# A change to a kernel

A Trainium2 kernel in raw Bass. Each change is traced through the code before it is run; then its result is given, and at the end why.

## The inputs

From the reference program:

~~~python
D_MODEL = 1024
BATCH = 1
SEQ = 512
DEPTH = 2
MLA_HEADS = 8
MLA_NOPE_DIM = 128
MLA_ROPE_DIM = 64
MLA_V_DIM = 128
MLA_Q_RANK = 384
MLA_KV_RANK = 256
ROPE_THETA = 10000.0
SWA_Q_HEADS = 16
SWA_KV_HEADS = 4
SWA_HEAD_DIM = 64
WINDOW = 128
REL_BUCKETS = 32
REL_MAX_DIST = 128
D_FF = 4 * D_MODEL
BLOCK = 128
LN_EPS = 1e-5
RMS_EPS = 1e-6
DEPTH_2 = 1
CHUNK = 64
Q_BLOCK = 128
EPS = 1e-6
MLSTM_HEADS = 4
MLSTM_HD = D_MODEL // MLSTM_HEADS
MLSTM_W = MLSTM_HEADS * MLSTM_HD
CONV_K = 4
DIFF_HEADS = 8
DIFF_HD = D_MODEL // (2 * DIFF_HEADS)
DIFF_W = DIFF_HEADS * 2 * DIFF_HD
RET_HEADS = 4
RET_HD = D_MODEL // RET_HEADS
RET_W = RET_HEADS * RET_HD
FFN_HIDDEN = -(-8 * D_MODEL // (3 * 256)) * 256
IN_SIZES = (MLSTM_W, MLSTM_W, MLSTM_W, MLSTM_W, MLSTM_HEADS, MLSTM_HEADS,
            DIFF_W, DIFF_W, DIFF_W,
            RET_W, RET_W, RET_W, RET_W,
            3 * D_MODEL)
N_IN = sum(IN_SIZES)
_drawn_inputs = setup_inputs
def setup_inputs(seed=0):
    out = dict(first_inputs(seed))
    for name, value in second_inputs(seed + 1).items():
        if name != "x":
            out[name + "_2"] = value
    return out
def setup_inputs(seed=0):
    import zlib
    import numpy as np
    out = dict(_drawn_inputs(seed))
    spreads = {}
    factors = {'mla_g_q': 8.0,
     'mla_g_kv': 8.0,
     'swa_sinks': 8.0,
     'rel_bias': 2.801,
     'diff_lambda_2': 4.661}
    for name, (base, spread) in spreads.items():
        noise = np.random.default_rng([zlib.crc32(name.encode()), seed]).standard_normal(out[name].shape)
        drawn = base * np.exp(spread * noise) if base else spread * noise
        out[name] = __import__('jax').numpy.asarray(drawn.astype(out[name].dtype))
    for name, factor in factors.items():
        out[name] = (out[name] * factor).astype(out[name].dtype)
    return out
~~~

## The kernel

This version passes the check below. Parts that the changes do not touch are left out, as marked.

~~~python
import numpy as np
from contextlib import ExitStack
P = 128
S = 512
T = S // P
D = 1024
KD = D // P
CH = 2048
MLA_HEADS, NOPE, ROPE, VDIM, QR, KVR = 8, 128, 64, 128, 384, 256
SWA_KV, SWA_DH, WINDOW, BUCKETS = 4, 64, 128, 32
SWA_G = 4
D_FF = 4 * D
# ... lines 13 to 18 left out
DIFF_SCALE = 64 ** -0.5
LAM_INIT = 0.2
PLAN = [
    ("xt", 0, 1, 2, 2, 0, 0),
    ("in", 4, 2, 2, 7, 1, 0),
# ... lines 24 to 31 stand in the diff
    ("pre", 0, 1, 2, 2, 0, 0),
    ("if", 1, 0, 2, 2, 0, 1),
    ("ml", 16, 16, 32, 8, 8, 8),
    ("mix0", 8, 4, 0, 0, 4, 0),
    ("ret", 16, 12, 32, 8, 8, 8),
# ... lines 37 to 44 left out
BASE, _at = {}, [0] * 6
for _name, *_n in PLAN:
    BASE[_name] = tuple(_at)
    _at = [a + b for a, b in zip(_at, _n)]
CHUNKS = _at[0]
def constants():
    f = np.float32
    i, j = np.arange(P)[:, None], np.arange(P)[None, :]
    half = ROPE // 2
    inv = (f(10000.0) ** (-np.arange(half, dtype=f) / f(half))).astype(f)
# ... lines 55 to 83 left out
class Tally:
    def __init__(self, sem):
        self.sem, self.base, self.k, self.i, self.per = sem, 0, 0, 0, 0
    def enter(self, i, per):
        self.base, self.k, self.i, self.per = self.base + self.k, 0, i, per
    def leave(self, n):
        assert self.k == self.per, (self.k, self.per)
        self.base, self.k, self.i, self.per = self.base + n * self.per, 0, 0, 0
    def value(self):
        return self.base + self.k + self.i * self.per
    def then(self, engine, instruction):
        self.k += 1
        instruction.then_inc(self.sem, 1)
        engine.wait_ge(self.sem, self.value())
def build(nc, a, out):
# ... lines 99 to 101 left out
    ALU, ACT, AX = mybir.AluOpType, mybir.ActivationFunctionType, mybir.AxisListType
    ds = bass.ds
    ctx = ExitStack()
    def sb(name, shape, dt=F32):
        return ctx.enter_context(nc.sbuf_tensor(name, shape, dt))
    def sem(name):
        return ctx.enter_context(nc.semaphore(name))
    X = sb("X", [P, T, D])
    Y = sb("Y", [P, T, D])
    XH, XL = sb("XH", [P, KD, S], F32R), sb("XL", [P, KD, S], F32R)
    YH, YL = sb("YH", [P, KD, S], F32R), sb("YL", [P, KD, S], F32R)
    RAW = [sb(f"RAW{s}", [P, CH]) for s in range(2)]
    WH = [sb(f"WH{s}", [P, CH], F32R) for s in range(2)]
    WL = [sb(f"WL{s}", [P, CH], F32R) for s in range(2)]
    GB = sb("GB", [P, 2, D])
    ident, identR = sb("ident", [P, P]), sb("identR", [P, P], F32R)
# ... lines 118 to 121 left out
    st = sb("st", [P, 256])
    xtmp = sb("xtmp", [P, 2, S])
    ar = sb("ar", [P, 10240])
    scr = nc.dram_tensor("toeplitz", (16, P, 3 * P), F32, kind="Internal").ap()
    A = [ctx.enter_context(nc.psum_tensor(f"A{t}", [P, S], F32)) for t in range(4)]
    B = [ctx.enter_context(nc.psum_tensor(f"B{m}", [P, S], F32)) for m in range(2)]
    C = [ctx.enter_context(nc.psum_tensor(f"C{m}", [P, S], F32)) for m in range(2)]
    def cut(at, *shape):
        n = int(np.prod(shape))
        assert at + n <= 10240
        v = ar[:, at:at + n]
        if len(shape) == 2:
            v = v.rearrange("p (a b) -> p a b", a=shape[0])
        if len(shape) == 3:
            v = v.rearrange("p (a b c) -> p a b c", a=shape[0], b=shape[1])
        return v
    def grid(t, k, n, at=0):
        return t[:, at:at + k * n].rearrange("p (k n) -> p k n", k=k)
    def f32(ap):
        return ap.bitcast(F32)
    def tok(t):
        return slice(t * P, (t + 1) * P)
# ... lines 144 to 149 left out
    hi_ready, lo_ready = sem("hi_ready"), sem("lo_ready")
    chunk_done = sem("chunk_done")
    tok_done = sem("tok_done")
    feat_done = sem("feat_done")
    a_free = [sem(f"a_free{t}") for t in range(4)]
    b_free = [sem(f"b_free{m}") for m in range(2)]
    c_free = [sem(f"c_free{m}") for m in range(2)]
# ... lines 157 to 163 left out
    def s_(name):
        if name not in stage_sems:
            stage_sems[name] = sem(name)
        return stage_sems[name]
    def slot(c):
        return c % 2
    def c_all_free(pe, n):
        pe.wait_ge(c_free[0], (n + 1) // 2)
        pe.wait_ge(c_free[1], n // 2)
# ... lines 173 to 180 left out
        _, ra, rb, n0, _, _ = BASE[phase]
        return eight_banks(ra + a, rb + b, n0, first)
    def wait_tok(e, t, g, c):
        if t < 3:
            e.wait_ge(tok_done, 3 * g + t + 1)
        else:
            e.wait_ge(chunk_done, c + 1)
    def wait_feat(e, m, f, c):
        if m == 0:
            e.wait_ge(feat_done, f + 1)
        else:
            e.wait_ge(chunk_done, c + 1)
    cosT, sinT = xtmp[:, 0, :], xtmp[:, 1, :]
    RELB, ONEHOT, WINDOW_T, HEADS_T = (ar[0:32, 4300:4316], ar[0:32, 4320:4704], ar[0:16, 4704:5088], Y[0:16, T - 1, 0:3 * P])
    CAUSAL_T, FUTURE_T, SINK_T, LAMB_T = cut(5500, P), cut(5628, P), cut(5760, 16), cut(5780, 4, 64)
    ROWS_T, LAMP_T = cut(4000, 2, P), cut(6040, 2, 64)
    M_QN, M_KN, M_QR, M_V = cut(0, 2, S), cut(1024, 2, S), cut(2048, S), cut(2560, T, 256)
# ... lines 198 to 206 stand in the diff
    L_H, L_O, L_M = cut(5128, T, 256), cut(6152, T, 256), cut(7176, S)
    L_PRE, L_ACC, DECAY = cut(7688, 2, 516), cut(8720, S), cut(7176, 4, S)
    F_V, F_Q, F_K, F_A = cut(0, T, D), cut(4096, 2, S), cut(5120, 2, S), cut(6144, 2, S)
    F_P = [cut(7168, 2, S), GB[:, 0, :].rearrange("p (e n) -> p e n", e=2)]
    F_PT, F_H, ALIBI = cut(8192, T, S), xtmp[:, 0, :], xtmp[:, 1, :]
    GATE = cut(5128, T, S)
    SQUARES = cut(4096, T, D)
    SILU_T, PROD_T = cut(0, 2, S), cut(1024, 2, S)
    SS, RS, MV, ST6, NMR = 0, 8, 16, 24, 72
    NM, SUM, RINV = 76, 84, 92
    W_MAX, W_NEG, W_SUM, W_ES, W_DEN, W_INV, NEGSINK, LAM = 100, 108, 116, 124, 132, 140, 148, 164
    NEGHALF, EPSILON = 168, 172
    U_COL, EM_COL, H_DEN, H_INV, H_SS, H_R, SLOPE = 192, 208, 224, 228, 232, 236, 240
    def stat(at, n=1):
        return st[:, at:at + n]
# ... lines 222 to 224 left out
    def _(sp):
        def load_x(t):
            sp.dma_start(X[:, t, :], a["x"][0, tok(t), :]).then_inc(x_in[t], 16)
        sp.dma_start(ident[:], a["c_ident"]).then_inc(ident_in, 16)
        def load(c, s, *pieces):
            if not isinstance(c, int) or c >= 2:
                sp.wait_ge(lo_ready, c - 1)
            for dst, src in pieces[:-1]:
                sp.dma_start(dst, src).then_inc(raw_more[s], 16)
            dst, src = pieces[-1]
            sp.dma_start(dst, src).then_inc(raw_in[s], 16)
        def rows(w):
            return w.rearrange("(k p) n -> p k n", p=P)
        def load_tokens(c0, w, halves=2):
# ... lines 239 to 255 left out
        for kh in range(2):
            g, w, r0 = grid(RAW[kh], 4, 512), w_in[:, 4 * kh:4 * kh + 4, :], QR + KVR
            half = ROPE // 2
# ... lines 259 to 263 left out
        c0 = BASE["pair"][0]
# ... lines 265 to 267 left out
        with sp.Fori(0, 4) as i:
            s = slot(c0)
            load(c0 + 2 * i, s, (grid(RAW[s], 2, 256), w_uv[:, :, ds(i * 256, 256)]))
            s = slot(c0 + 1)
            g, hw, half = grid(RAW[s], 3, 512), NOPE + ROPE, ROPE // 2
            load(c0 + 1 + 2 * i, s,
                 *[(g[:, :, 128 * h:128 * h + 128], w_uq[:, :, ds(i * (2 * hw) + hw * h, NOPE)]) for h in range(2)],
                 *[(g[:, :, 256 + 64 * h:256 + 64 * h + 64], w_uq[:, :, ds(i * (2 * hw) + hw * h + NOPE, ROPE)]) for h in range(2)],
                 *[(g[:, :, 384 + 64 * h + half * q:384 + 64 * h + half * q + half],
                    w_uq[:, :, ds(i * (2 * hw) + hw * h + NOPE + half * (1 - q), half)]) for h in range(2) for q in range(2)],
# ... lines 278 to 297 stand in the diff
        OFF = dict(mq=0, mk=D, mv=2 * D, mo=3 * D, gate_if=4 * D, dq=4 * D + 8, dk=5 * D + 8, dv=6 * D + 8,
                   rq=7 * D + 8, rk=8 * D + 8, rv=9 * D + 8, rg=10 * D + 8, gates=11 * D + 8)
        c0 = BASE["if"][0]
        load(c0, slot(c0), (grid(RAW[slot(c0)], 8, 256), w[:, :, OFF["gate_if"]:OFF["gate_if"] + 256]))
        def load_heads(c0, names):
            with sp.Fori(0, 4) as i:
                for j, name in enumerate(names):
                    s = slot(c0 + j)
                    load(c0 + j + 4 * i, s, (grid(RAW[s], 8, 256), w[:, :, ds(i * 256 + OFF[name], 256)]))
# ... lines 307 to 320 left out
        c0 = BASE["diff"][0]
# ... lines 322 to 327 left out
        c0, w_up, w_down = BASE["ffn"][0], rows(a["w_ffn_in_2"][0]), rows(a["w_ffn_out_2"][0])
# ... lines 329 to 345 left out
    def _(pe):
        def mm(dst, l, r, first, last):
            return nc.tensor.matmul(dst, l, r, start=first, stop=last)
        def mm3(dst, lh, ll, rh, rl, first, last):
            mm(dst, lh, rh, first, False)
            mm(dst, lh, rl, False, False)
            return mm(dst, ll, rh, False, last)
        def tokens(c, s, xh, xl, k0, nk, n, rnd, first=True, last=True, ready=None):
            pe.wait_ge(lo_ready, c + 1)
            wh, wl = grid(WH[s], nk, n), grid(WL[s], nk, n)
            for t in range(T):
                if first:
                    pe.wait_ge(a_free[t], rnd)
                for j in range(nk):
                    k = k0 + j
                    if ready and t == 0:
                        ready(k)
                    m = mm3(A[t][:, 0:n], xh[:, k, tok(t)], xl[:, k, tok(t)], wh[:, j, :], wl[:, j, :],
                            first and j == 0, last and j == nk - 1)
                if t == T - 1:
                    m.then_inc(chunk_done, 1)
                elif last:
                    m.then_inc(tok_done, 1)
        def tokens_full(c0, r0, xh, xl, ready=None):
# ... lines 370 to 373 left out
        def features(c, s, xh, xl, use, use1=None, ready=None):
            pe.wait_ge(lo_ready, c + 1)
            wh, wl = grid(WH[s], KD, 256), grid(WL[s], KD, 256)
            for m in range(2):
                pe.wait_ge(b_free[m], use1 if m and use1 is not None else use)
                for k in range(KD):
                    if ready and m == 0:
                        ready(k)
                    r = mm3(B[m][:], wh[:, k, tok(m)], wl[:, k, tok(m)], xh[:, k, :], xl[:, k, :], k == 0, k == KD - 1)
                r.then_inc(feat_done if m == 0 else chunk_done, 1)
# ... lines 384 to 402 left out
        def ready_of(name):
            banks = banks_of(name)
            def ready(k):
                _, free, n = banks[k]
                pe.wait_ge(free, n + 1)
            return ready
        pe.wait_ge(ident_in, 16)
        transposed_tiles("xt", X, lambda t: (x_in[t], 16))
        _, ra, rb, n0, _, _ = BASE["in"]
# ... lines 412 to 450 left out
        c0, ra, rb, n0, _, _ = BASE["pair"]
        pe.wait_ge(s_("kr_ready"), 1)
        with pe.Fori(0, 4) as i:
# ... lines 454 to 474 left out
            def with_position(h, q):
                n, rows = (q + 1) * P, slice(64 * h, 64 * h + 64)
# ... lines 477 to 485 left out
            for h in range(2):
                for q in range(T):
                    u = n0 + 4 * h + q
                    pe.wait_ge(c_free[u % 2], u // 2 + 4 * i)
# ... lines 490 to 494 left out
                for b in range(2):
                    pe.wait_ge(c_free[b], (n0 + 4 * h + 4 + 1 - b) // 2 + 4 * i)
# ... lines 497 to 505 left out
        transposed_tiles("ln0", Y, lambda t: (s_("ln0_g"), t + 1))
        def mlp(name, before):
            c0, ra, rb, _, _, _ = BASE[name]
            with pe.Fori(0, 4) as i:
                c = c0 + 8 * i
                for j in range(4):
                    features(c + j, slot(c0 + j), XH, XL, rb // 2 + 4 * i + j, None, None if j else ready_of(before))
                for h in range(2):
                    for kh in range(2):
                        j = 4 + 2 * h + kh
                        pe.wait_ge(s_(name + "_y"), 8 * i + 4 * kh + 4)
# ... lines 517 to 568 stand in the diff
        transposed_tiles("ln2", Y, lambda t: (s_("ln2_g"), t + 1))
        mlp("mlp1", "ln2")
        transposed_tiles("pre", Y, lambda t: (s_("pre_n"), t + 1))
        c0, _, rb, n0, _, _ = BASE["if"]
        s = slot(c0)
        pe.wait_ge(lo_ready, c0 + 1)
        wh, wl = grid(WH[s], KD, 256), grid(WL[s], KD, 256)
        for m in range(2):
            pe.wait_ge(b_free[m], rb // 2)
            for k in range(KD):
                cols = slice(4 * m, 4 * m + P)
# ... lines 580 to 582 left out
            r.then_inc(feat_done if m == 0 else chunk_done, 1)
        features(BASE["ml"][0], slot(BASE["ml"][0]), XH, XL, BASE["ml"][2] // 2)
        for m, src in enumerate((G_U, G_EM)):
            b = (n0 + m) % 2
            pe.wait_ge(c_free[b], (n0 + m) // 2)
# ... lines 588 to 591 left out
        def head_transposed(name, i, n0, src):
            pe.wait_ge(s_(name + "_h"), T * i + T)
            for m in range(2):
                b = (n0 + m) % 2
                pe.wait_ge(c_free[b], (n0 + m) // 2 + i)
# ... lines 597 to 618 left out
        c0, ra, rb, n0, _, _ = BASE["ml"]
# ... lines 620 to 658 left out
        c0, ra, rb, n0, _, _ = BASE["ret"]
# ... lines 660 to 675 left out
        c0, ra, rb, n0, _, _ = BASE["diff"]
# ... lines 677 to 758 left out
        c, ra, rb, _, _, _ = BASE["ffn"]
# ... lines 760 to 772 left out
    def _(act):
        def split(c, per=0, i=0, more=None):
            if c >= CHUNKS:
                return
            s = slot(c)
            act.wait_ge(raw_in[s], 16 * (c // 2 + 1) + i * (16 * (per // 2)))
            if more is not None:
                act.wait_ge(raw_more[s], more)
            if c >= 2:
                act.wait_ge(chunk_done, c - 1 + i * per)
            n = 4 * QR if c < 2 else CH
            nc.scalar.activation(WH[s][:, 0:n], RAW[s][:, 0:n], ACT.Copy).then_inc(hi_ready, 1)
        def copy(dst, src, scale=1.0):
            return nc.scalar.activation(dst, src, ACT.Copy, scale=scale)
        def hi_transposed(name, dst, g=None, b=None):
# ... lines 788 to 799 left out
        split(2, more=16 * 6)
        act.wait_ge(s_("st_zero"), 1)
        def latents(n, wait, at, width):
            for t in range(T):
                wait(t)
                nc.scalar.activation(C_N[:, t, at:at + width], A[t][:, 0:width], ACT.Square, scale=width ** -0.5,
                                     accum_out=stat(SS + 4 * n + t)).then_inc(s_("in_ss"), 1)
# ... lines 807 to 811 left out
        split(3, more=16 * 6)
# ... lines 813 to 822 left out
        c0, ra, rb, n0, g0, _ = BASE["pair"]
        def pair(i, ahead):
# ... lines 825 to 835 left out
            for h in range(2):
                for q in range(T):
                    n, at = (q + 1) * P, q * (q + 1) // 2 * P
                    act.wait_ge(s_("pair_m"), 8 * i + 4 * h + q + 1)
                    nc.scalar.activation(M_P[:, h, at:at + n], A[q][:, 0:n], ACT.Exp, bias=stat(NM + 4 * h + q),
                                         accum_out=stat(SUM + 4 * h + q)).then_inc(a_free[q], 1)
# ... lines 842 to 856 left out
        def splits(c0, n):
            for c in range(c0, c0 + n):
                split(c + 1)
        def normalize(name, t):
            act.wait_ge(s_(name + "_r"), t + 1)
            nc.scalar.activation(Y[:, t, :], Y[:, t, :], ACT.Identity, scale=stat(RS + t),
                                 bias=stat(NMR + t)).then_inc(s_(name + "_n"), 1)
# ... lines 864 to 867 left out
        def mlp(name):
            c0, _, _, _, _, f0 = BASE[name]
            with act.Fori(0, 4) as i:
                for j in range(4):
                    split(c0 + j + 1, 8, i)
                    for m in range(2):
                        if m == 0:
                            act.wait_ge(feat_done, f0 + j + 1 + i * 4)
                        else:
                            act.wait_ge(chunk_done, c0 + j + 1 + i * 8)
                        nc.scalar.activation(R_T[:, m, :], B[m][:], ACT.Relu).then_inc(b_free[m], 1)
                        act.wait_ge(s_(name + "_sq"), 8 * i + 2 * j + m + 1)
                        copy(YH[:, 2 * j + m, :], SQ_T[:, m, :]).then_inc(s_(name + "_hi"), 1)
                for j in range(4, 8):
                    split(c0 + j + 1, 8, i)
        mlp("mlp0")
# ... lines 884 to 923 stand in the diff
        mlp("mlp1")
        def mean_square(name, t):
            act.wait_ge(s_(name + "_x"), t + 1)
            nc.scalar.activation(Y[:, t, :], X[:, t, :], ACT.Square, scale=D ** -0.5,
                                 accum_out=stat(H_SS + t)).then_inc(s_(name + "_ss"), 1)
        def over_root(name, t):
            act.wait_ge(s_(name + "_r"), t + 1)
            copy(Y[:, t, :], X[:, t, :], stat(H_R + t)).then_inc(s_(name + "_n"), 1)
# ... lines 932 to 943 left out
        nc.scalar.activation(G_L, G_T, ACT.Exp, scale=-1.0).then_inc(s_("if_e"), 1)
        split(BASE["ml"][0] + 1)
        act.wait_ge(s_("if_e"), 1)
        nc.scalar.activation(G_L, G_L, ACT.Ln, bias=1.0).then_inc(s_("if_l"), 1)
        c0, ra, rb, n0, g0, f0 = BASE["ml"]
        def head_rms(name, i, inv):
            for t in range(T):
# ... lines 951 to 958 left out
                nc.scalar.activation(xtmp[:, t // 2, 256 * (t % 2):256 * (t % 2) + 256], L_H[:, t, :], ACT.Square, scale=256 ** -0.5,
                                     accum_out=stat(H_SS + t)).then_inc(s_(name + "_ss"), 1)
# ... lines 961 to 983 left out
        def mlstm_head(i, ahead):
# ... lines 985 to 990 left out
            for j in range(T):
                n = S - j * P
                act.wait_ge(s_("ml_w"), T * i + j + 1)
                nc.scalar.activation(L_A[:, j, 0:n], A[j][:, 0:n], ACT.Exp, scale=-1.0,
                                     bias=st[:, ds(i + (U_COL + 4 * j), 1)]).then_inc(a_free[j], 1)
# ... lines 996 to 1004 left out
        nc.scalar.activation(G_EM, G_EM, ACT.Exp, scale=-1.0).then_inc(s_("if_g"), 1)
# ... lines 1006 to 1011 left out
        def mix(name, split_to):
            c0, _, _, _, g0, _ = BASE[name]
# ... lines 1014 to 1023 left out
        c0, ra, rb, n0, g0, f0 = BASE["ret"]
# ... lines 1025 to 1046 left out
        c0, _, _, _, g0, _ = BASE["dv"]
# ... lines 1048 to 1053 left out
        c0, ra, rb, n0, _, f0 = BASE["diff"]
# ... lines 1055 to 1120 left out
        c0, ra, _, _, g0, _ = BASE["wout"]
# ... lines 1122 to 1134 left out
        c, ra, rb, _, _, f0 = BASE["ffn"]
# ... lines 1136 to 1159 left out
    def _(dve):
        step = Tally(dve_step)
        tt, stt, ts = nc.vector.tensor_tensor, nc.vector.scalar_tensor_tensor, nc.vector.tensor_scalar
        def then(x):
            step.then(dve, x)
        def split(c, per=0, i=0):
            if c >= CHUNKS:
                return
            s = slot(c)
            dve.wait_ge(hi_ready, c + 1 + i * per)
            n = 4 * QR if c < 2 else CH
            tt(WL[s][:, 0:n], RAW[s][:, 0:n], f32(WH[s][:, 0:n]), ALU.subtract).then_inc(lo_ready, 1)
# ... lines 1172 to 1200 left out
        _, _, rb, n0, _, _ = BASE["in"]
# ... lines 1202 to 1221 left out
        c0, ra, rb, n0, _, _ = BASE["pair"]
        def pair(i, ahead):
# ... lines 1224 to 1235 left out
            def row_max(h, q):
                dve.wait_ge(s_("pair_s"), 8 * i + 4 * h + q + 1)
                nc.vector.tensor_reduce(stat(NM + 4 * h + q), A[q][:, 0:(q + 1) * P], AX.X, ALU.max,
                                        negate=True).then_inc(s_("pair_m"), 1)
# ... lines 1240 to 1255 left out
            for h in range(2):
                dve.wait_ge(s_("pair_hi"), 2 * i + h + 1)
                tt(XL[:, ds(i * 2 + h, 1), :].rearrange("p a n -> p (a n)"), B[h][:],
                   f32(XH[:, ds(i * 2 + h, 1), :]).rearrange("p a n -> p (a n)"), ALU.subtract).then_inc(b_free[h], 1)
# ... lines 1260 to 1270 left out
        def gain(ln, n, t):
# ... lines 1272 to 1277 left out
            else:
                then(x)
                tt(X[:, t, :], Y[:, t, :], GB[:, 1, :], ALU.add).then_inc(s_("pre_x"), 1)
        def norm_steps(ln, n, t):
            moments(ln, t)
            if t >= 1:
                gain(ln, n, t - 1)
            if t == T - 1:
                gain(ln, n, t)
# ... lines 1287 to 1293 stand in the diff
                    wait_tok(dve, t, g0 + h, c0 + 2 * h + 1)
                    stt(Y[:, t, 512 * h:512 * h + 512], X[:, t, 512 * h:512 * h + 512], ALPHA, A[t][:], ALU.mult, ALU.add).then_inc(a_free[t], 1)
                    dve.wait_ge(a_free[t], ra + h + 1)
                    if h == 0:
                        half_moments(t, 0)
                    else:
                        norm_steps(ln, n, t)
        dve.wait_ge(s_("toeplitz_out"), 16)
        residual("wo0", "ln0", 0)
        lo_transposed("ln0", XH, XL, b=ln_b(0))
        def mlp(name, before, ln, n):
            c0, ra, rb, _, g0, f0 = BASE[name]
            for t in range(T):
                dve.wait_ge(s_(before + "_y"), t + 1)
            def group(i, last):
                for j in range(4):
                    split(c0 + j + 1, 8, i)
                    for m in range(2):
                        n8 = 8 * i + 2 * j + m
                        dve.wait_ge(b_free[m], rb // 2 + j + 1 + i * 4)
                        tt(SQ_T[:, m, :], R_T[:, m, :], R_T[:, m, :], ALU.mult).then_inc(s_(name + "_sq"), 1)
                        dve.wait_ge(s_(name + "_hi"), n8 + 1)
                        tt(YL[:, 2 * j + m, :], SQ_T[:, m, :], f32(YH[:, 2 * j + m, :]), ALU.subtract).then_inc(s_(name + "_y"), 1)
                for h in range(2):
                    split(c0 + 4 + 2 * h + 1, 8, i)
                    split(c0 + 4 + 2 * h + 2, 8, i)
                    for t in range(T):
                        if t < 3:
                            dve.wait_ge(tok_done, 3 * (g0 + h) + t + 1 + i * 6)
                        else:
                            dve.wait_ge(chunk_done, c0 + 6 + 2 * h + i * 8)
                        y = Y[:, t, 512 * h:512 * h + 512]
                        tt(y, y, A[t][:], ALU.add).then_inc(a_free[t], 1)
# ... lines 1327 to 1329 left out
                                half_moments(t, 0)
                            else:
                                norm_steps(ln, n, t)
            with dve.Fori(0, 3) as i:
                group(i, False)
# ... lines 1335 to 1394 stand in the diff
        mlp("mlp1", "ln2", "ln3", 3)
        lo_transposed("pre", XH, XL, g=NG0)
        c0, _, _, _, _, f0 = BASE["if"]
        split(c0 + 1)
        nc.vector.memset(L_PRE, 0.0).then_inc(s_("ml_zero"), 1)
        then(nc.vector.memset(G_0, 0.0))
        wait_feat(dve, 0, f0, c0)
        ts(G_I, B[0][:], GATEB[:, 0:1], None, ALU.add).then_inc(b_free[0], 1)
        wait_feat(dve, 1, f0, c0)
        ts(G_F, B[1][:], GATEB[:, 1:2], None, ALU.add).then_inc(b_free[1], 1)
        dve.wait_ge(b_free[1], BASE["if"][2] // 2 + 1)
        stt(G_T, G_F, -1.0, G_F, ALU.mult, ALU.max).then_inc(s_("if_abs"), 1)
# ... lines 1407 to 1413 left out
        tt(G_EM, G_B, G_M, ALU.add).then_inc(s_("if_m"), 1)
        def values_by_token(name, i):
            for t in range(T):
                dve.wait_ge(s_(name + "_r"), T * i + t + 1)
                stt(L_H[:, t, :], L_H[:, t, :], stat(H_R + t), L_O[:, t, :], ALU.mult, ALU.mult).then_inc(s_(name + "_h"), 1)
# ... lines 1419 to 1424 left out
        c0, ra, rb, n0, _, f0 = BASE["ml"]
# ... lines 1426 to 1472 left out
        def mix(name, n, split_to):
            c0, ra, _, _, g0, _ = BASE[name]
# ... lines 1475 to 1490 left out
        c0, ra, rb, n0, _, f0 = BASE["ret"]
# ... lines 1492 to 1517 left out
        c0 = BASE["dv"][0]
        for c in range(c0, c0 + 4):
            split(c + 1)
        c0, ra, rb, n0, _, f0 = BASE["diff"]
# ... lines 1522 to 1600 left out
        c0 = BASE["wout"][0]
# ... lines 1602 to 1612 left out
        c, ra, rb, _, g0, f0 = BASE["ffn"]
        use, done, silus = rb // 2, 0, 0
        for n, tiles in enumerate((8, 8, 6)):
# ... lines 1616 to 1628 left out
            c, f0, use, done = c + tiles, f0 + tiles, use + tiles, done + tiles
# ... lines 1630 to 1644 left out
    def _(pool):
        step = Tally(pool_step)
        tt, ts = nc.gpsimd.tensor_tensor, nc.gpsimd.tensor_scalar
        def then(x):
            step.then(pool, x)
# ... lines 1650 to 1655 left out
        for dst, src in (
                (CAUSAL_T, a["c_causal"]), (FUTURE_T, a["c_future"]),
                (cosT, a["c_cos"]), (sinT, a["c_sin"]), (RELB, a["rel_bias"]), (ONEHOT, a["c_onehot"]),
                (WINDOW_T, a["c_window"]), (stat(SLOPE, 8), a["c_slope"]),
                (SINK_T, a["swa_sinks"].broadcast_to([P, 16])),
                (LAMB_T.rearrange("p a n -> p (a n)"),
# ... lines 1662 to 1676 left out
        for at, n, m, src in vectors:
            pool.dma_start(ROWS_T[at:at + n, m, :], src).then_inc(rows_in, 16)
        def load_gb(*vs):
            for n, v in enumerate(vs):
                pool.dma_start(GB[:, n, :], flat(v).broadcast_to([P, D])).then_inc(gb_in, 16)
        load_gb(a["ln_mix_g"][0], a["ln_mix_b"][0])
        def over_root(dst, src, eps, signal):
            then(ts(stat(dst), stat(src), eps, None, ALU.add))
            tt(stat(dst), stat(dst), stat(NEGHALF), ALU.pow).then_inc(signal, 1)
# ... lines 1686 to 1690 left out
        pool.dma_start(scr, HEADS_T.unsqueeze(1).broadcast_to([16, P, 3 * P])).then_inc(s_("toeplitz_out"), 16)
        def layer_norm(ln, t):
# ... lines 1693 to 1695 left out
            ts(stat(NMR + t), stat(MV + 2 * t), stat(RS + t), -1.0, ALU.mult, ALU.mult).then_inc(s_(ln + "_r"), 1)
        def layer_norms(ln, ahead):
            for t in range(T):
                layer_norm(ln, t)
            for t in range(T):
                pool.wait_ge(s_(ln + "_g"), t + 1)
                x = tt(X[:, t, :], Y[:, t, :], GB[:, 1, :], ALU.add)
                if ahead:
                    then(x)
                else:
                    x.then_inc(s_(ln + "_x"), 1)
            if ahead:
                pool.wait_ge(s_(ln + "_t"), KD)
                for t in range(T):
# ... lines 1710 to 1738 stand in the diff
            if t < T:
                layer_norm("ln3", t)
            if t >= 2:
                pool.wait_ge(s_("pre_ss"), t - 1)
                over_root(H_R + t - 2, H_SS + t - 2, RMS_EPS, s_("pre_r"))
        def heads_rms(name):
            with pool.Fori(0, 4) as i:
                step.enter(i, T)
# ... lines 1747 to 1752 left out
        pool.wait_ge(chunk_done, BASE["mix0"][0] + 1)
# ... lines 1754 to 1770 left out
        ra = BASE["wout"][1]
# ... lines 1772 to 1795 left out
~~~

## The check

Each version is built for the chip and then run in the instruction-level simulator with its race detector on. The run must end, and the outputs must be finite and agree with the reference within bounds. A version can fail by a data race, a semaphore race, a deadlock, NaN or inf, wrong values, a read of memory that it has not written, or a refusal by the build. The simulator fills memory that was never written with NaN and refuses most reads of bytes that still belong to an earlier tile. The race detector takes semaphore waits and drains, with what follows from them, as order. Queue order serves between TensorE's matmuls and transposes, except in the row-tile case below; on another engine it does not order a compute instruction's write after an earlier compute instruction's read, whatever the distance. It also counts as data races, when nothing orders them, two engines on one PSUM bank and 32-partition quadrant, reads included; two matmuls from different row tiles of one tiling mode into one bank and quadrant; and two Pool instructions in which different Q7 cores both read or both write the same 16 partitions, the cores being counted from each operand's start partition. A wait on an engine's compute instruction covers its earlier compute instructions. Most reads of SBUF or PSUM bytes last written under another tensor's name are refused, padding included.

## Change 1, to the kernel above

~~~diff
--- before.py
+++ after.py
@@ -24,8 +24,7 @@
     ("pair", 8, 12, 32, 32, 4, 0),
     ("wo0", 4, 3, 2, 2, 2, 0),
     ("mlp0", 32, 9, 34, 2, 8, 16),
-    ("kv", 3, 1, 4, 0, 1, 2),
-    ("swa", 4, 8, 24, 32, 0, 4),
+    ("swa", 6, 9, 4, 32, 1, 5),
     ("ot", 0, 1, 2, 2, 0, 0),
     ("wo1", 4, 3, 2, 2, 2, 0),
     ("mlp1", 32, 8, 32, 0, 8, 16),
@@ -198,9 +197,8 @@
     M_P, M_PT, M_T, M_KR = cut(3584, 2, 1280), cut(6144, T, S), cut(8192, 2, S), cut(9216, S)
     C_N = cut(0, T, QR + KVR)
     R_T, SQ_T = cut(0, 2, S), cut(1024, 2, S)
-    W_K = [cut(9216, 2, S), xtmp[:]]
-    W_V, W_Q, W_KG = cut(0, T, 256), cut(1024, 2, 2, S), cut(3072, 2, S)
-    W_B, W_S, W_PT = cut(4096, 2, 4, 256), cut(6144, 2, 4, 256), cut(8192, 2, S)
+    W_V, W_Q, W_KG = cut(0, T, 256), cut(1024, 2, 2, S), cut(3072, SWA_KV, S)
+    W_B, W_S, W_PT = cut(5120, 2, 4, 256), cut(7168, 2, 4, 256), cut(9216, 2, S)
     G_I, G_F, G_T, G_L = cut(0, S), cut(512, S), cut(1024, S), cut(1536, S)
     G_B, G_U, G_EM, G_0, G_M = cut(2048, S), cut(2560, S), cut(3072, S), cut(3584, S), cut(9232, S)
     L_Q, L_K, L_V, L_A = cut(0, 2, S), cut(1024, 2, S), cut(2048, T, 258), cut(3080, T, S)
@@ -278,20 +276,10 @@
                  (grid(RAW[s], 2, 256, 1536), w_uk[:, :, ds(i * 256, 256)]))
         load_tokens(BASE["wo0"][0], a["mla_w_o"][0])
         load_mlp(BASE["mlp0"][0], a["mlp_w_up"][0], a["mlp_w_down"][0])
-        c0, w_kv = BASE["kv"][0], rows(a["kv_w_shared"])
-        s = slot(c0)
-        load(c0, s, (grid(RAW[s], 8, 256), w_kv[:, :, 0:256]))
-        s = slot(c0 + 1)
-        g = grid(RAW[s], 8, 256)
-        load(c0 + 1, s, *[(g[:, :, 128 * j + 64 * e:128 * j + 64 * e + 64],
-                           w_kv[:, :, 128 * j + 64 * (1 - e):128 * j + 64 * (1 - e) + 64]) for j in range(2) for e in range(2)])
-        s = slot(c0 + 2)
-        load(c0 + 2, s, (grid(RAW[s], 8, 256), w_kv[:, :, 256:512]))
-        c0 = BASE["swa"][0]
-        with sp.Fori(0, 2) as i:
-            for u in range(2):
-                s = slot(c0 + u)
-                load(c0 + u + 2 * i, s, (grid(RAW[s], 8, 256), rows(a["swa_w_q"][0])[:, :, ds(i * 512 + 256 * u, 256)]))
+        c0, w_kv, w_q = BASE["swa"][0], rows(a["kv_w_shared"]), rows(a["swa_w_q"][0])
+        for j, src in enumerate((w_kv[:, :, 0:256], w_q[:, :, 0:256], w_kv[:, :, 256:512],
+                                 w_q[:, :, 256:512], w_q[:, :, 512:768], w_q[:, :, 768:1024])):
+            load(c0 + j, slot(c0 + j), (grid(RAW[slot(c0 + j)], 8, 256), src))
         load_tokens(BASE["wo1"][0], a["swa_w_o"][0])
         load_mlp(BASE["mlp1"][0], a["mlp_w_up"][1], a["mlp_w_down"][1])
         w = rows(a["w_in_2"][0])
@@ -517,52 +505,76 @@
                         tokens(c + j, slot(c0 + j), YH, YL, 4 * kh, 4, 512, ra + 2 * i + h, kh == 0, kh == 1)
         mlp("mlp0", "ln0")
         transposed_tiles("ln1", Y, lambda t: (s_("ln1_g"), t + 1))
-        c0, ra, rb, _, _, _ = BASE["kv"]
-        for u in range(2):
-            features(c0 + u, slot(c0 + u), XH, XL, rb // 2 + u, None, None if u else ready_of("ln1"))
-        tokens(c0 + 2, slot(c0 + 2), XH, XL, 0, 8, 256, ra)
         c0, ra, rb, n0, _, _ = BASE["swa"]
-        for t in range(T):
-            pe.wait_ge(a_free[t], BASE["kv"][1] + 1)
-        with pe.Fori(0, 2) as i:
-            for u in range(2):
-                features(c0 + u + 2 * i, slot(c0 + u), XH, XL, rb // 2 + u + 2 * i)
-        with pe.Fori(0, 2) as i:
-            def block_scores(j):
-                u, n, bank = j // T, j % T, 2 * (j % 2)
-                w, k_at = (2 * P if n else P), max(n - 1, 0) * P
-                if n == 0:
-                    pe.wait_ge(s_("swa_k"), 2 * i + u + 1)
+        features(c0, slot(c0), XH, XL, rb // 2, None, ready_of("ln1"))
+        features(c0 + 1, slot(c0 + 1), XH, XL, rb // 2 + 1)
+        tokens(c0 + 2, slot(c0 + 2), XH, XL, 0, KD, 256, ra)
+        pe.wait_ge(s_("swa_k"), 1)
+        def query_part(p):
+            g, m, half = 1 + p // 4, p // 2 % 2, p % 2
+            c = c0 + 2 + g
+            wh, wl = grid(WH[slot(c)], KD, 256), grid(WL[slot(c)], KD, 256)
+            if p % 4 == 0:
+                pe.wait_ge(lo_ready, c + 1)
+            if p == 0:
+                pe.wait_ge(b_free[0], rb // 2 + 2)
+            elif half == 0:
+                pe.wait_ge(s_("swa_q"), p // 2)
+            for k in range(4 * half, 4 * half + 4):
+                r = mm3(B[0][:], wh[:, k, tok(m)], wl[:, k, tok(m)], XH[:, k, :], XL[:, k, :], k == 0, k == KD - 1)
+            if half:
+                r.then_inc(chunk_done if m else feat_done, 1)
+        def block_scores(j):
+            g, n, bank = j // T, j % T, 2 * (j % 2)
+            w, k_at = (2 * P if n else P), max(n - 1, 0) * P
+            if j == 0:
+                for m in range(2):
+                    pe.wait_ge(b_free[m], rb // 2 + 2)
+            elif n == 0:
+                pe.wait_ge(s_("swa_q"), 2 * g)
+            for e in range(2):
+                pe.wait_ge(a_free[bank + e], ra + 1 + j // 2)
+            for q in range(2):
                 for e in range(2):
-                    pe.wait_ge(a_free[bank + e], ra + j // 2 + 4 * i)
-                for q in range(2):
-                    for e in range(2):
-                        rows = slice(64 * e, 64 * e + 64)
-                        r = mm(A[bank + e][:, 256 * q:256 * q + w], W_Q[rows, u, q, tok(n)], W_KG[rows, u, k_at:k_at + w], True, True)
-                        if q == 1:
-                            r.then_inc(s_("swa_s"), 1)
-            block_scores(0)
-            block_scores(1)
-            for j in range(2 * T):
-                u, n, z = j // T, j % T, j % 2
-                pe.wait_ge(s_("swa_p"), 8 * i + j + 1)
-                for kb in range(2):
-                    pe.wait_ge(c_free[kb], (n0 + 1 - kb) // 2 + j + 8 * i)
-                    todo = [(h, kb) for h in range(4)] if n else [(2 * kb, 0), (2 * kb + 1, 0)]
-                    for x, (h, blk) in enumerate(todo):
-                        r = nc.tensor.transpose(C[kb][:, tok(x)], W_S[:, z, h, blk * P:blk * P + P], ident[:])
-                    r.then_inc(s_("swa_t"), 1)
-                if j + 2 < 2 * T:
-                    block_scores(j + 2)
-                for kb in range(2):
-                    pe.wait_ge(c_free[kb], (n0 + 1 - kb) // 2 + j + 1 + 8 * i)
-                pe.wait_ge(b_free[z], rb // 2 + 4 + j // 2 + 4 * i)
-                blocks = (0, 1) if n else (1,)
-                for h in range(4):
-                    for kb in blocks:
-                        r = mm(B[z][:, 64 * h:64 * h + 64], W_PT[:, kb, tok(h)],
-                               W_V[:, n - 1 + kb, ds(i * 128 + 64 * u, 64)], kb == blocks[0], kb == 1)
-                r.then_inc(s_("swa_o"), 1)
+                    rows = slice(64 * e, 64 * e + 64)
+                    r = mm(A[bank + e][:, 256 * q:256 * q + w], W_Q[rows, g % 2, q, tok(n)], W_KG[rows, g, k_at:k_at + w], True, True)
+                    if q == 1:
+                        r.then_inc(s_("swa_s"), 1)
+        def block_weights(j):
+            z = j % 2
+            pe.wait_ge(s_("swa_p"), j + 1)
+            for kb in range(2):
+                pe.wait_ge(c_free[kb], (n0 + 1 - kb) // 2 + j)
+                todo = [(h, kb) for h in range(4)] if j % T else [(2 * kb, 0), (2 * kb + 1, 0)]
+                for x, (h, blk) in enumerate(todo):
+                    r = nc.tensor.transpose(C[kb][:, tok(x)], W_S[:, z, h, blk * P:blk * P + P], ident[:])
+                r.then_inc(s_("swa_t"), 1)
+        def block_values(j):
+            g, n = j // T, j % T
+            for kb in range(2):
+                pe.wait_ge(c_free[kb], (n0 + 1 - kb) // 2 + j + 1)
+            if j == 0:
+                pe.wait_ge(b_free[1], rb // 2 + 2)
+            else:
+                pe.wait_ge(s_("swa_y"), j)
+            blocks = (0, 1) if n else (1,)
+            for h in range(4):
+                for kb in blocks:
+                    r = mm(B[1][:, 64 * h:64 * h + 64], W_PT[:, kb, tok(h)], W_V[:, n - 1 + kb, 64 * g:64 * g + 64],
+                           kb == blocks[0], kb == 1)
+            r.then_inc(s_("swa_o"), 1)
+        block_scores(0)
+        block_scores(1)
+        query_part(0)
+        query_part(1)
+        for j in range(SWA_KV * T):
+            block_weights(j)
+            if j + 2 < SWA_KV * T:
+                block_scores(j + 2)
+            if j + 2 < 12:
+                query_part(j + 2)
+            block_values(j)
+        pe.wait_ge(s_("swa_y"), SWA_KV * T)
         b_all_free(BASE["ot"][2])
         transposed("ot", Y)
         tokens_full(BASE["wo1"][0], BASE["wo1"][1], YH, YL, ready_of("ot"))
@@ -884,40 +896,44 @@
         for t in range(T):
             normalize("ln1", t)
         hi_transposed("ln1", XH, b=ln_b(1))
-        c0, _, _, _, g0, f0 = BASE["kv"]
-        for u in range(2):
-            split(c0 + u + 1, more=16 * 6 + 512 + 48 if u == 0 else None)
-            wait_feat(act, 0, f0 + u, c0 + u)
-            copy(W_K[u][:, 0, :], B[0][:]).then_inc(b_free[0], 1)
+        c0, _, _, _, g0, f0 = BASE["swa"]
+        split(c0 + 1)
+        for m in range(2):
+            wait_feat(act, m, f0, c0)
+            copy(W_KG[0:64, 2 * m, :], B[m][0:64, :])
+            copy(W_KG[64:128, 2 * m + 1, :], B[m][64:128, :]).then_inc(b_free[m], 1)
+        split(c0 + 2)
+        def query(g, m):
+            act.wait_ge(feat_done, f0 + 2 + g) if m == 0 else act.wait_ge(chunk_done, c0 + (2 if g == 0 else 3 + g))
+            return copy(W_Q[:, g % 2, m, :], B[0][:], SWA_DH ** -0.5)
+        query(0, 0).then_inc(b_free[0], 1)
         split(c0 + 3)
         for t in range(T):
             wait_tok(act, t, g0, c0 + 2)
             copy(W_V[:, t, :], A[t][:, 0:256]).then_inc(a_free[t], 1)
-        c0, ra, rb, n0, _, f0 = BASE["swa"]
-        act.wait_ge(s_("ln1_x"), T)
-        with act.Fori(0, 2) as i:
-            for u in range(2):
-                split(c0 + u + 1, 2, i)
-                act.wait_ge(feat_done, f0 + u + 1 + i * 2)
-                copy(Y[:, 0:2, ds(i * 512 + 256 * u, 256)], B[0][:].rearrange("p (a n) -> p a n", a=2),
-                     SWA_DH ** -0.5).then_inc(b_free[0], 1)
-        with act.Fori(0, 2) as i:
-            def block_exp(j):
-                w, z = (2 * P if j % T else P), j % 2
-                act.wait_ge(s_("swa_m"), 8 * i + j + 1)
-                for h in range(4):
-                    nc.scalar.activation(W_S[:, z, h, 0:w], W_S[:, z, h, 0:w], ACT.Exp, bias=stat(W_NEG + 4 * z + h),
-                                         accum_out=stat(W_SUM + 4 * z + h))
-                nc.scalar.activation(stat(W_ES + 4 * z, 4), stat(W_ES + 4 * z, 4), ACT.Exp).then_inc(s_("swa_p"), 1)
-            block_exp(0)
-            for j in range(2 * T):
-                act.wait_ge(s_("swa_t"), 16 * i + 2 * j + 1)
-                dst = W_PT[:, 0, :] if j % T else W_PT[:, 1, 0:256]
-                copy(dst, C[0][:, 0:512 if j % T else 256]).then_inc(c_free[0], 1)
-                if j + 1 < 2 * T:
-                    block_exp(j + 1)
+        def block_exp(j):
+            w, z = (2 * P if j % T else P), j % 2
+            act.wait_ge(s_("swa_m"), j + 1)
+            for h in range(4):
+                nc.scalar.activation(W_S[:, z, h, 0:w], W_S[:, z, h, 0:w], ACT.Exp, bias=stat(W_NEG + 4 * z + h),
+                                     accum_out=stat(W_SUM + 4 * z + h))
+            nc.scalar.activation(stat(W_ES + 4 * z, 4), stat(W_ES + 4 * z, 4), ACT.Exp).then_inc(s_("swa_p"), 1)
+        block_exp(0)
+        split(c0 + 4)
+        query(1, 0).then_inc(s_("swa_q"), 1)
+        for j in range(SWA_KV * T):
+            act.wait_ge(s_("swa_t"), 2 * j + 1)
+            dst = W_PT[:, 0, :] if j % T else W_PT[:, 1, 0:256]
+            copy(dst, C[0][:, 0:512 if j % T else 256]).then_inc(c_free[0], 1)
+            if j + 1 < SWA_KV * T:
+                block_exp(j + 1)
+            if j % 2 and j + 2 < 12:
+                g, m = 1 + (j + 2) // 4, (j + 2) // 2 % 2
+                query(g, m).then_inc(s_("swa_q"), 1)
+            if j in (2, 6, 10):
+                split(c0 + 5 + j // 4)
         hi_transposed("ot", YH)
-        splits(BASE["wo1"][0], 4)
+        splits(BASE["wo1"][0] + 1, 3)
         for t in range(T):
             normalize("ln2", t)
         hi_transposed("ln2", XH, b=ln_b(2))
@@ -1287,7 +1303,7 @@
         def residual(name, ln, n):
             c0, ra, _, _, g0, _ = BASE[name]
             for h in range(2):
-                if h or n:
+                if h or n % 2:
                     split(c0 + 2 * h + 1)
                 split(c0 + 2 * h + 2)
                 for t in range(T):
@@ -1335,60 +1351,58 @@
             group(3, True)
         mlp("mlp0", "ln0", "ln1", 1)
         lo_transposed("ln1", XH, XL, b=ln_b(1))
-        c0, _, _, _, _, f0 = BASE["kv"]
-        for u in range(2):
-            split(c0 + u + 1)
-            wait_feat(dve, 1, f0 + u, c0 + u)
-            nc.vector.tensor_copy(W_K[u][:, 1, :], B[1][:]).then_inc(b_free[1], 1)
+        c0, ra, rb, n0, _, f0 = BASE["swa"]
+        split(c0 + 1)
+        for m in range(2):
+            dve.wait_ge(b_free[m], rb // 2 + 1)
+            nc.vector.tensor_copy(W_KG[64:128, 2 * m, :], W_KG[0:64, 2 * m, :])
+            x = nc.vector.tensor_copy(W_KG[0:64, 2 * m + 1, :], W_KG[64:128, 2 * m + 1, :])
+        x.then_inc(s_("swa_k"), 1)
+        split(c0 + 2)
+        dve.wait_ge(chunk_done, c0 + 2)
+        ts(W_Q[:, 0, 1, :], B[1][:], SWA_DH ** -0.5, None, ALU.mult).then_inc(b_free[1], 1)
         split(c0 + 3)
-        c0, ra, rb, n0, _, f0 = BASE["swa"]
         dve.wait_ge(s_("ln1_x"), T)
-        with dve.Fori(0, 2) as i:
-            for u in range(2):
-                split(c0 + u + 1, 2, i)
-                dve.wait_ge(chunk_done, c0 + u + 1 + i * 2)
-                ts(Y[:, 2:4, ds(i * 512 + 256 * u, 256)], B[1][:].rearrange("p (a n) -> p a n", a=2), SWA_DH ** -0.5, None,
-                   ALU.mult).then_inc(b_free[1], 1)
-        with dve.Fori(0, 2) as i:
-            step.enter(i, 2 * T * 4)
-            def block_max(j):
-                u, n, z, bank = j // T, j % T, j % 2, 2 * (j % 2)
-                w = 2 * P if n else P
-                if n == 0:
-                    dve.wait_ge(s_("bias_in%d" % u), 32 * i + 32)
-                for e in range(2):
-                    dve.wait_ge(s_("swa_s"), 16 * i + 2 * j + e + 1)
-                    tt(W_S[:, z, 2 * e:2 * e + 2, 0:w],
-                       A[bank + e][:].rearrange("p (q n) -> p q n", q=2)[:, :, 0:w],
-                       W_B[:, u, 2 * e:2 * e + 2, 256 - w:256], ALU.add).then_inc(a_free[bank + e], 1)
-                for e in range(2):
-                    dve.wait_ge(a_free[bank + e], ra + j // 2 + 1 + 4 * i)
-                then(nc.vector.tensor_reduce(stat(W_MAX + 4 * z, 4), W_S[:, z, :, 0:w], AX.X, ALU.max, negate=True))
-                sink = st[:, ds(i * 8 + (NEGSINK + 4 * u), 4)]
-                then(tt(stat(W_NEG + 4 * z, 4), stat(W_MAX + 4 * z, 4), sink, ALU.min))
-                tt(stat(W_ES + 4 * z, 4), stat(W_NEG + 4 * z, 4), sink, ALU.subtract).then_inc(s_("swa_m"), 1)
-            def block_out(j):
-                u, n, z = j // T, j % T, j % 2
-                dve.wait_ge(s_("swa_o"), 8 * i + j + 1)
-                y = Y[:, n, ds(i * 512 + 256 * u, 256)].rearrange("p (q e d) -> p e q d", q=2, e=2)
-                inv = stat(W_INV + 4 * z, 4).rearrange("p (e q) -> p e q", e=2).unsqueeze(3).broadcast_to([P, 2, 2, 64])
-                tt(y, B[z][:, 0:256].rearrange("p (e q d) -> p e q d", e=2, q=2), inv, ALU.mult).then_inc(b_free[z], 1)
-            block_max(0)
-            block_max(1)
-            for j in range(2 * T):
-                z = j % 2
-                dve.wait_ge(s_("swa_p"), 8 * i + j + 1)
-                then(tt(stat(W_DEN + 4 * z, 4), stat(W_SUM + 4 * z, 4), stat(W_ES + 4 * z, 4), ALU.add))
-                then(nc.vector.reciprocal(stat(W_INV + 4 * z, 4), stat(W_DEN + 4 * z, 4)))
-                dve.wait_ge(s_("swa_t"), 16 * i + 2 * j + 2)
-                dst = W_PT[:, 1, :] if j % T else W_PT[:, 1, 256:512]
-                nc.vector.tensor_copy(dst, C[1][:, 0:512 if j % T else 256]).then_inc(c_free[1], 1)
-                if j >= 1:
-                    block_out(j - 1)
-                if j + 2 < 2 * T:
-                    block_max(j + 2)
-            block_out(2 * T - 1)
-        step.leave(2)
+        def block_max(j):
+            g, n, z, bank = j // T, j % T, j % 2, 2 * (j % 2)
+            w = 2 * P if n else P
+            if n == 0:
+                dve.wait_ge(s_("bias_in%d" % (g % 2)), 32 * (g // 2) + 32)
+            for e in range(2):
+                dve.wait_ge(s_("swa_s"), 2 * j + e + 1)
+                tt(W_S[:, z, 2 * e:2 * e + 2, 0:w],
+                   A[bank + e][:].rearrange("p (q n) -> p q n", q=2)[:, :, 0:w],
+                   W_B[:, g % 2, 2 * e:2 * e + 2, 256 - w:256], ALU.add).then_inc(a_free[bank + e], 1)
+            for e in range(2):
+                dve.wait_ge(a_free[bank + e], ra + 2 + j // 2)
+            then(nc.vector.tensor_reduce(stat(W_MAX + 4 * z, 4), W_S[:, z, :, 0:w], AX.X, ALU.max, negate=True))
+            sink = stat(NEGSINK + 4 * g, 4)
+            then(tt(stat(W_NEG + 4 * z, 4), stat(W_MAX + 4 * z, 4), sink, ALU.min))
+            tt(stat(W_ES + 4 * z, 4), stat(W_NEG + 4 * z, 4), sink, ALU.subtract).then_inc(s_("swa_m"), 1)
+        def block_out(j):
+            g, n, z = j // T, j % T, j % 2
+            dve.wait_ge(s_("swa_o"), j + 1)
+            y = Y[:, n, 256 * g:256 * g + 256].rearrange("p (q e d) -> p e q d", q=2, e=2)
+            inv = stat(W_INV + 4 * z, 4).rearrange("p (e q) -> p e q", e=2).unsqueeze(3).broadcast_to([P, 2, 2, 64])
+            tt(y, B[1][:, 0:256].rearrange("p (e q d) -> p e q d", e=2, q=2), inv, ALU.mult).then_inc(s_("swa_y"), 1)
+        block_max(0)
+        block_max(1)
+        split(c0 + 4)
+        for j in range(SWA_KV * T):
+            z = j % 2
+            dve.wait_ge(s_("swa_p"), j + 1)
+            then(tt(stat(W_DEN + 4 * z, 4), stat(W_SUM + 4 * z, 4), stat(W_ES + 4 * z, 4), ALU.add))
+            then(nc.vector.reciprocal(stat(W_INV + 4 * z, 4), stat(W_DEN + 4 * z, 4)))
+            dve.wait_ge(s_("swa_t"), 2 * j + 2)
+            dst = W_PT[:, 1, :] if j % T else W_PT[:, 1, 256:512]
+            nc.vector.tensor_copy(dst, C[1][:, 0:512 if j % T else 256]).then_inc(c_free[1], 1)
+            if j >= 1:
+                block_out(j - 1)
+            if j + 2 < SWA_KV * T:
+                block_max(j + 2)
+            if j in (2, 6, 10):
+                split(c0 + 5 + j // 4)
+        block_out(SWA_KV * T - 1)
         lo_transposed("ot", YH, YL)
         residual("wo1", "ln2", 2)
         lo_transposed("ln2", XH, XL, b=ln_b(2))
@@ -1710,29 +1724,19 @@
                     ts(Y[:, t, :], X[:, t, :], ALPHA, None, ALU.mult).then_inc(s_(ln + "_y"), 1)
         layer_norms("ln0", True)
         load_gb(a["ln_mlp_g"][0], a["ln_mlp_b"][0])
+        pool.wait_ge(s_("toeplitz_out"), 16)
+        def load_bias(g):
+            for e in range(2):
+                rows = bass.AP(scr.tensor, (4 * g + e) * 3 * P * P + P - 1, [[3 * P - 1, P], [2 * 3 * P * P, 2], [1, 2 * P]])
+                pool.dma_start(W_B[:, g % 2, 2 * e:2 * e + 2, :], rows).then_inc(s_("bias_in%d" % (g % 2)), 16)
+        load_bias(0)
+        load_bias(1)
         layer_norms("ln1", False)
         pool.wait_ge(s_("ln1_x"), T)
         load_gb(a["ln_mix_g"][1], a["ln_mix_b"][1])
-        pool.wait_ge(s_("toeplitz_out"), 16)
-        rb = BASE["swa"][2]
-        for g in range(SWA_KV):
-            for m in range(2):
-                pool.wait_ge(b_free[m], rb // 2 + g + 1)
-            if g >= 2:
-                pool.wait_ge(s_("swa_s"), 8 * (g - 1))
-            then(nc.gpsimd.tensor_copy(W_Q[:, g % 2].rearrange("p q (a n) -> p (q a) n", a=2), Y[:, :, 256 * g:256 * g + 256]))
-            for e in range(2):
-                rows = slice(64 * e, 64 * e + 64)
-                x = nc.gpsimd.tensor_copy(W_KG[rows, g % 2, :], W_K[int(e != g % 2)][rows, g // 2, :])
-                if e == 0:
-                    then(x)
-            x.then_inc(s_("swa_k"), 1)
-            pool.wait_ge(s_("swa_k"), g + 1)
-            if g >= 2:
-                pool.wait_ge(s_("swa_m"), 4 * (g - 1))
-            for e in range(2):
-                rows = bass.AP(scr.tensor, (4 * g + e) * 3 * P * P + P - 1, [[3 * P - 1, P], [2 * 3 * P * P, 2], [1, 2 * P]])
-                pool.dma_start(W_B[:, g % 2, 2 * e:2 * e + 2, :], rows).then_inc(s_("bias_in%d" % (g % 2)), 16)
+        for g in (2, 3):
+            pool.wait_ge(s_("swa_m"), 4 * (g - 1))
+            load_bias(g)
         layer_norms("ln2", True)
         load_gb(a["ln_mlp_g"][1], a["ln_mlp_b"][1])
         for t in range(T + 2):
~~~

### Trace

1. Hunks in order.
- PLAN: `kv`+`swa` (7 chunks, A 9, B 28, C 32, tok 1, feat 6) becomes `("swa", 6, 9, 4, 32, 1, 5)`.
- Layout: `W_K` goes; `W_KG` holds 4 groups; `W_B`, `W_S`, `W_PT` move up 1024 words.
- SP: six one-piece loads, in the order k, q0, v, q1, q2, q3.
- PE: unrolled 16 blocks; query projections in B[0] halves; values in B[1]; new `swa_q`, `swa_y`.
- ACT: writes `W_KG` and `W_Q` directly; splits move; `wo1` splits start later.
- DVE: `residual` condition `n % 2`; cross-partition K copies; block loop unrolled.
- Pool: bias DMAs before `ln1`; gather copies removed.

2. PLAN against the increments. Chunks: c0 and c0+1 through `features`, c0+2 through `tokens`, c0+3..5 through `query_part`, each raising `chunk_done` once: 6. Feat: 2 + 3 = 5. Tok: t=0..2, one group. A: one token round plus 16 blocks over two bank pairs, 1+8 = 9. B: two `features`, two uses per bank, 4. C: 16×2 = 32. All six agree.

3. Layout. `W_V` 0–1024, `W_Q` 1024–3072, `W_KG` 3072–5120, `W_B` 5120–7168, `W_S` 7168–9216, `W_PT` 9216–10240. The end equals the 10240 bound in `cut`, with no overlap inside the phase.

4. Does every split happen once, in order? The last trip of `mlp0` reaches `split(c0)` of the next phase. ACT then does c0+1, +2, +3, +4, and `split(c0 + 5 + j // 4)` at j=2, 6, 10 gives +5, +6, +7. `wo1` starts at c0+6, so +7 is wo1+1; `splits(BASE["wo1"][0] + 1, 3)` gives wo1+2..4. DVE: the same list, then `residual("wo1", "ln2", 2)` skips wo1+1 because h=0 and 2%2=0, and does +2, +3, +4. `wo0` with n=0 behaves as before. The lists match.

5. Do the splits wait on something behind them? ACT `split(c0+5)` needs `chunk_done` c0+4, given by part 3 at PE trip 1; ACT is at trip 2. `split(c0+6)` needs part 7 (PE trip 5), at trip 6. `split(c0+7)` needs part 11 (PE trip 9), at trip 10. SP's load of c0+5 waits `lo_ready` c0+4, raised by DVE's `split(c0+3)` before its loop. These close.

6. `raw_more`. The removed load had three extra pieces in slot 1 and its wait `16 * 6 + 512 + 48` goes with it. The new loads have one piece each. Whether a later unprinted split carries a `more` total is left out; nothing printed depends on one. The chunk parity shift is absorbed by `slot(c)` and `c // 2 + 1`.

7. K placement. ACT writes `W_KG[0:64, 2 * m, :]` and `W_KG[64:128, 2 * m + 1, :]`, the increment on the second copy. DVE waits `b_free[m]` ≥ rb//2+1, then copies each half to the other partitions. Is a copy from start partition 0 to 64 legal? The Trainium skill's VectorE page judges input and output start quadrants separately, and a mismatch with earlier ones only holds the instruction; the hang needs two SBUF tensor inputs, and a copy has one. All four groups are filled on all 128 partitions. `swa_k` sits on the last copy, covering the three before it and, through DVE's waits, ACT's. PE waits `swa_k` ≥ 1 before block 0.

8. Is the first query right? c0+1 puts heads 2m and 2m+1 of group 0 in B[m]. ACT's `query(0, 0)` waits `feat_done` f0+2; DVE waits `chunk_done` c0+2 and writes `W_Q[:, 0, 1, :]`. Block 0 waits both `b_free[m]` ≥ rb//2+2. On `b_free[1]` ACT makes increment one and DVE increment two, the latter after PE passed its wait for the first; no two increments can meet one wait.

9. Later queries. Part 0 is g=1, m=0, half 0; part 3 closes chunk c0+3; part 11 closes c0+5. ACT issues (1,0) before its loop, then j=1 (1,1), j=3 (2,0), j=5 (2,1), j=7 (3,0), j=9 (3,1): six `swa_q` increments. Part 0 waits `b_free[0]` ≥ rb//2+2 and each even part p from 2 on waits `swa_q` ≥ p//2, so B[0] is read before its reuse. `query(2, m)` waits `chunk_done` c0+5, `query(3, 0)` waits `feat_done` f0+5, matching the order of parts.
The halves interleave with A, C and B[1] matmuls. Can that spoil accumulation? The Trainium skill's PSUM page clears written bits per 2 KiB bank, and no other start lands in B[0]; k==0 starts and k==7 stops.

10. `W_Q` reuse: can (2,0) overwrite group 0 while block 3 reads it? ACT waits part 5, issued at PE trip 3 after `block_scores(5)`. The check says a wait on an engine's compute instruction covers its earlier compute instructions, so block 3 is finished. (3,0) waits part 9, after `block_scores(9)`, and group 1 ends at block 7. Closed. In the other direction block 4 waits `swa_q` 2, block 8 waits 4, block 12 waits 6.

11. Scores banks. Block j waits `a_free` ≥ ra+1+j//2: blocks 0 and 1 need ACT's `W_V` copies, block 2 needs DVE's block 0, block 15 needs ra+8. DVE waits ra+2+j//2 after its own increments. Row tiles e=0 and e=1 write different banks. Those waits also cover all four `W_V` tiles.

12. Values in the single bank B[1]. Block 0 waits `b_free[1]` ≥ rb//2+2; block j waits `swa_y` ≥ j. At trip j DVE copies C[1] and only then does `block_out(j - 1)`, which needs `swa_o` j from the preceding values. No cycle. `W_PT` is rewritten after `swa_t` of the next block, and those transposes follow the earlier values matmuls on PE. `W_INV` is reused two trips later; the DEN instruction's own step wait completes the intervening `block_out`, including at j=15, where `block_max` is absent.

13. Trial of the handshake. Start: block 0 scores → DVE `block_max(0)`, `block_max(1)`, then `split(c0+4)` awaiting ACT; ACT does `block_exp(0)`, `split(c0+4)`, which needs only chunk c0+2. Parts 0 and 1 need `lo_ready` c0+4, from before. Middle, PE trip 6: part 8 needs `swa_q` 4, from ACT trip 5, which needs part 7 from PE trip 5. Part 8's `lo_ready` c0+6 comes from DVE trip 2. Last, trip 15: no scores or parts; `block_out(15)` raises `swa_y` to 16, which PE awaits before `ot`. It ends.

14. Bias prefetch: is 5120–7168 dead when Pool issues it? `M_P` (to 6144) and `M_PT` (6144–8192) belong to `pair`. `layer_norms("ln0", True)` waits `ln0_g`, which follows DVE's residual on `wo0`, itself after PE's `pair` work. The printed MLP uses only 0–2048 of `ar`. `toeplitz_out` ≥ 16 precedes the DRAM read. Group 2 reloads slot 0 after `swa_m` ≥ 4, group 3 slot 1 after `swa_m` ≥ 8; DVE waits 64 for both, each being two DMAs of 16 in full. Closed.

15. Y. Removed stashes leave only `block_out` writing Y; DVE waits `ln1_x` ≥ T, after Pool's last reads. PE's `swa_y` wait precedes the `ot` transposes. ACT's removed `ln1_x` wait went with its Y writes. B[0]'s last reader, (3,1), was awaited by block 12.

16. Values: score columns q and rows e mean head 4g+2q+e, matching bias rows `4 * g + e` stepped by two heads, sink `NEGSINK + 4 * g` and the `(q e d)` output order. V uses 64g, equal to the old i*128+64u.

17. No printed line yields a fault. The riskiest new access is ACT rewriting `W_Q[:, g % 2, m, :]` during the blocks, closed by its wait on parts issued after the old group's scores. Residual doubt is unprinted later `raw_more` totals. The forecast is a pass.

Verdict before the run: it passes the check (chance of passing: 82 in 100).

### Result

The version passed the check.

## Why change 1 passed

A near version deadlocked:

~~~text
DeadlockException: Deadlock detected!
simulate(): machine quiescent with 16 timeline(s) still parked — deadlock:
  Core 0: DVE waits for PE, PE waits for ACT, ACT waits for DVE.
  The program has branches, so an instruction said to be still to come may never run.
  Core 0: DVE is stuck at I-10928 (TensorTensor, kernel.py:1370): swa_s (Sem150) is 0 and must be >= 1. PE I-2159 (Matmult, kernel.py:336) would add 1, but comes 3 instructions after I-2156, where PE is stuck; 31 more instructions would add to it.
[cut]
~~~

From that version to this one:

~~~diff
--- before.py
+++ after.py
@@ -520,5 +520,5 @@
                 pe.wait_ge(b_free[0], rb // 2 + 2)
             elif half == 0:
-                pe.wait_ge(s_("swa_q"), 2 + p // 2)
+                pe.wait_ge(s_("swa_q"), p // 2)
             for k in range(4 * half, 4 * half + 4):
                 r = mm3(B[0][:], wh[:, k, tok(m)], wl[:, k, tok(m)], XH[:, k, :], XL[:, k, :], k == 0, k == KD - 1)
@@ -528,6 +528,9 @@
             g, n, bank = j // T, j % T, 2 * (j % 2)
             w, k_at = (2 * P if n else P), max(n - 1, 0) * P
-            if n == 0:
-                pe.wait_ge(s_("swa_q"), 2 * g + 2)
+            if j == 0:
+                for m in range(2):
+                    pe.wait_ge(b_free[m], rb // 2 + 2)
+            elif n == 0:
+                pe.wait_ge(s_("swa_q"), 2 * g)
             for e in range(2):
                 pe.wait_ge(a_free[bank + e], ra + 1 + j // 2)
~~~

Block 0 is the fragile point: it must wait for its query without waiting on anything behind its own scores. Here `if j == 0:` waits `b_free[m]` at `rb // 2 + 2`, raised by `query(0, 0).then_inc(b_free[0], 1)` and DVE's `W_Q[:, 0, 1, :]` scaling, both issued before the block loop. `swa_q` counts only groups 1 to 3: six increments, which the waits 2, 4, 6 of blocks 4, 8, 12 match.

The near version waited `2 * g + 2` for every group, so block 0 needed `swa_q` 2. Its first increment, `query(1, 0)`, comes after ACT's `block_exp(0)`, which waits `swa_m` from `block_max(0)`, which waits `swa_s` from block 0. The message shows that ring: DVE waits for PE, PE for ACT, ACT for DVE, with `swa_s` at 0. One increment plus "31 more" is 16 blocks times 2. The message does not name the semaphore at PE's I-2156, but the `swa_q` wait is the only wait up to block 0's scores that the repair removes.

Not run: with block 0 alone repaired, the older offset `2 + p // 2` would ask for 7 at part 10, and `2 * g + 2` for 8 at block 12, against a total of six. The deciding rule comes from the code: a wait must be met by increments that do not depend on what it holds back.

On a chip. No chip run of this version is shown, and a pass in the simulator leaves that open.

The trace in hindsight. Steps 8, 9 and 13 decided it: the first query on `b_free`, the six `swa_q` increments, and the walked handshake. Step 9 is false in "`query(2, m)` waits `chunk_done` c0+5": that holds for m=1 only; `query(2, 0)` waits `feat_done` f0+4, which part 5 raises. The conclusion stands, and step 10 uses part 5 correctly. Step 14 rests partly on left-out lines, which may use the same range of `ar`. `CAUSAL_T`, `FUTURE_T`, `SINK_T`, `LAMB_T` and `LAMP_T` also lie in the new `W_B` range, but they add no doubt: ACT's `M_P` and `M_PT` writes in `pair` already cover them, and the version before passed. The pass settles that doubt, and step 6's about later `raw_more` totals, for the simulator only.

To carry over. When part of a producer's work moves ahead of a loop onto another semaphore, recount the loop's waits against the increments left, and check that the first trip's wait is met by an instruction that does not itself depend on that trip.
